# A change to a kernel

A Trainium2 kernel in raw Bass. Each change is traced through the code before it is run; then its result is given, and at the end why.

## The inputs

From the reference program:

~~~python
D_MODEL = 1024
BATCH = 1
SEQ = 256
DEPTH = 1
RW_HEAD_DIM = 64
RW_WIDTH = D_MODEL // 2
RW_HEADS = RW_WIDTH // RW_HEAD_DIM
RW_DECAY_RANK = 64
RW_ICLR_RANK = 64
RW_GATE_RANK = 128
RW_GN_EPS = 64e-5
RET_QK_DIM = 64
RET_QK_WIDTH = D_MODEL // 2
RET_HEADS = RET_QK_WIDTH // RET_QK_DIM
RET_V_DIM = 2 * RET_QK_DIM
RET_V_WIDTH = RET_HEADS * RET_V_DIM
RET_CHUNK = 128
ROPE_BASE = 10000.0
RET_GN_EPS = 1e-5
D_FF = 2816
CONV_WIDTH = 3
RMS_EPS = 1e-6
RW_SIZES = (RW_WIDTH, RW_WIDTH, RW_WIDTH, RW_DECAY_RANK, RW_ICLR_RANK, RW_GATE_RANK)
RET_SIZES = (RET_QK_WIDTH, RET_QK_WIDTH, RET_V_WIDTH, RET_V_WIDTH)
RW_COLS = sum(RW_SIZES)
RET_COLS = sum(RET_SIZES)
IN_SIZES = (RW_COLS, RET_COLS, D_MODEL, D_MODEL)
IN_COLS = sum(IN_SIZES)
DEPTH_2 = 2
N_A_LAYERS = DEPTH_2 // 2
N_B_LAYERS = DEPTH_2 - N_A_LAYERS
SSM_EXPAND = 2
D_INNER = SSM_EXPAND * D_MODEL
SSM_HEAD_DIM = 64
SSM_HEADS = D_INNER // SSM_HEAD_DIM
SSM_GROUPS = 4
SSM_HPG = SSM_HEADS // SSM_GROUPS
def setup_inputs(seed=0):
    out = dict(first_inputs(seed))
    for name, value in second_inputs(seed + 1).items():
        if name != "x":
            out[name + "_2"] = value
    return out
def setup_inputs(seed=0):
    import zlib
    import numpy as np
    out = dict(_drawn_inputs(seed))
    spreads = {}
    factors = {'rw_w2': 8.0,
     'rw_lnx_b': 8.0,
     'ffn_conv_b': 6.115,
     'ssm_conv_b_2': 3.968,
     'kv_norm_w_2': 8.0,
     'k_norm_w_2': 8.0,
     'attn_norm_w_2': 8.0,
     'q_norm_w_2': 8.0,
     'attn_sinks_2': 34.393,
     'ple_norm_w_2': 8.0}
    for name, (base, spread) in spreads.items():
        noise = np.random.default_rng([zlib.crc32(name.encode()), seed]).standard_normal(out[name].shape)
        drawn = base * np.exp(spread * noise) if base else spread * noise
        out[name] = jnp.asarray(drawn.astype(out[name].dtype))
    for name, factor in factors.items():
        out[name] = (out[name] * factor).astype(out[name].dtype)
    return out
~~~

## The kernel

This version passes the check below. Parts that the changes do not touch are left out, as marked.

~~~python
from contextlib import ExitStack
import numpy as np
import concourse.bass as bass
from concourse import mybir
F32 = mybir.dt.float32
F32R = mybir.dt.float32r
I32 = mybir.dt.int32
ALU = mybir.AluOpType
ACT = mybir.ActivationFunctionType
AX = mybir.AxisListType
P = 128
D = 1024
KT = D // P
T = 256
GAMMA = [1.0 - 2.0 ** (-5 - h) for h in range(8)]
LEVELS = 7
def constants():
# ... lines 18 to 35 left out
    where, at = {}, 0
    for n, a in parts.items():
        where[n] = (at, a.shape[1])
        at += a.shape[1]
    return where, np.concatenate([np.asarray(a, np.float32) for a in parts.values()], axis=1)
RW = (6, 2, 3, 0, 1, 4, 5)
def weight_units():
# ... lines 43 to 46 left out
    def rows(name, w, c0):
# ... lines 48 to 110 left out
def build(nc, io, out, where, ncols):
    ctx = ExitStack()
    with ctx:
# ... lines 114 to 116 left out
        def sem(name):
            if name not in sems:
                sems[name] = ctx.enter_context(nc.semaphore(name))
            return sems[name]
        consts = sb("consts", [P, ncols])
# ... lines 122 to 127 left out
        lora = sb("lora", [P, 2, 512])
        masks = nc.alloc_sbuf_tensor_at("masks", [P, 4, P], F32R, offset=lora_at)
# ... lines 130 to 139 left out
        def const(name):
            a, n = where[name]
            return consts[:, a:a + n]
        ident = const("ident")
# ... lines 144 to 189 left out
        ro = lora
# ... lines 191 to 197 left out
        cbm = postw[:, :].rearrange("p (a b) -> p a b", a=2)
        xs = ar(12288, 2, 2048)
        cacc = ar(22528, 4, T)
        xd = ar(16384, 2, 2048)
# ... lines 202 to 207 stand in the diff
        prow, pT = ar(2048, 2, T), two(2560, 3072, 2, T)
        psg = ar(3584, 2, 512)
        xT2 = two(20480, 22528, KT, T)
        kvr = ar(4096, 2, 512)
# ... lines 212 to 224 left out
        dtv, adt, acs = sm(200, 2, 32), sm(264, 2, 32), sm(328, 2, 32)
        tot, dte, eac = sm(392, 32), sm(424, 32), sm(456, 32)
        arow = sm(488, 32)
        dtT = lora[:, 1, 0:T]
        nacs = sm(136, 2, 32)
# ... lines 230 to 246 left out
        for g, parts in enumerate(STAGES):
            at = STAGE_AT[g]
            for name, r0, n in parts:
                colat[(name, r0)] = at
                at += n
        def pc(name, j, r0=0):
            a = colat[(name, r0)] + j
            return cols[:, a:a + 1]
        def pcs(name, n, r0=0):
            a = colat[(name, r0)]
# ... lines 257 to 266 left out
        index = {u[0]: n for n, u in enumerate(units)}
# ... lines 268 to 283 left out
        def take(pe, key, bank):
            if uses[bank]:
                pe.wait_ge(psum_emptied[bank], uses[bank])
            uses[bank] += 1
            use_of[key] = (bank, uses[bank])
            return PS[bank]
        def fill(ins, key):
            ins.then_inc(psum_full[use_of[key][0]], 1)
        def full(eng, key):
            bank, n = use_of[key]
            eng.wait_ge(psum_full[bank], n)
            return PS[bank]
        def empty(ins, key):
            ins.then_inc(psum_emptied[use_of[key][0]], 1)
        def emptied(eng, *keys):
            for key in keys:
                bank, n = use_of[key]
                eng.wait_ge(psum_emptied[bank], n)
# ... lines 302 to 304 left out
        STEPS = [(g, n, hf) for g in range(4) for n in range(2) for hf in range(2)]
        UNITS = [(n, u, o, gh) for u in range(2) for n in range(2) for o in range(2) for gh in range(n + 1)]
        HEADS = [4 if n == 0 else 2 for n, _, _, _ in UNITS]
        block = ctx.enter_context(nc.Block())
        @block.tensor
        def _(pe):
            mm = pe.matmul
            def turns(key, bank, ins):
                ps = take(pe, key, bank)
                for j, a in enumerate(ins):
                    m, n = a.shape
                    last = pe.transpose(ps[0:n, j * P:j * P + m], a, ident[0:m, 0:m])
                fill(last, key)
# ... lines 318 to 384 left out
            def rows(name, keys, banks, x, ready=None):
# ... lines 386 to 484 left out
            for n in range(2):
# ... lines 486 to 502 left out
                for k in range(1, LEVELS):
# ... lines 504 to 513 left out
                    for q in range(2):
                        emptied(pe, ("t1", n, k, q))
                        for key, a, b, bank in ((("x", n, k, q), invT, t1, 2 * q), (("xt", n, k, q), t1, invT, 2 * q + 1)):
# ... lines 517 to 519 left out
                            for e in range(4):
                                hd = 4 * q + e
# ... lines 522 to 534 left out
                for p in range(4):
                    if n:
                        mm(ps[:, P * p:P * p + P], zr[:, p, n, 0:P], s0[:, p, :], start=True, stop=False)
                    for o in range(2):
                        hd = 2 * p + o
# ... lines 540 to 552 left out
                for p in range(4):
                    if n:
                        mm(ps[:, P * p:P * p + P], zr[:, p, n, P:2 * P], s0[:, p, :], start=True, stop=False)
                    for o in range(2):
                        hd = 2 * p + o
# ... lines 558 to 570 left out
            def scores_of(n):
                for o in range(2):
# ... lines 573 to 577 left out
                    fill(last, ("s", n, o))
            def outputs_of(n):
# ... lines 580 to 582 left out
                for g in range(2):
                    ps = take(pe, ("o", n, g), 4 + g)
                    for e in range(2):
                        p = 2 * g + e
                        if n:
                            mm(ps[:, 256 * e:256 * e + 256], qT[:, p, P:2 * P], rst[:, p, :], start=True, stop=False)
                        for o in range(2):
                            hd = 2 * p + o
                            last = mm(ps[:, 256 * e + P * o:256 * e + P * o + P], sT[:, hd, :],
                                      vr[:, n, P * hd:P * hd + P], start=(n == 0), stop=(n == 0 or o == 1))
                    fill(last, ("o", n, g))
            emptied(pe, ("rv0", 0), ("rv1", 0), ("rv0", 1), ("rv1", 1))
            for g in range(2):
                ps = take(pe, ("R", g), g)
                for e in range(2):
                    p = 2 * g + e
                    last = mm(ps[:, 256 * e:256 * e + 256], kr[:, 0, P * p:P * p + P], vr[:, 0, 256 * p:256 * p + 256],
                              start=True, stop=True)
                fill(last, ("R", g))
# ... lines 602 to 611 left out
            for i in range(2):
                turns(("yT", i), 2 + i, [yrow[:, i, P * p:P * p + P] for p in range(4)])
            dense("yT")
            dense("end")
            def o_turns(i):
                pe.wait_ge(sem("o_rows"), i + 1)
                for q in range(2):
                    turns(("oT", i, q), 4 + 2 * i + q,
# ... lines 620 to 623 left out
            def m_turns(i):
                pe.wait_ge(sem("merged"), i + 1)
                for q in range(2):
                    turns(("mT", i, q), 2 * i + q, [mrow[:, i, P * (4 * q + j):P * (4 * q + j) + P] for j in range(4)])
# ... lines 628 to 638 left out
            for j in range(11):
                for v, name in enumerate("gv"):
# ... lines 641 to 646 left out
            def x_turns(q):
                pe.wait_ge(sem("xbc_ready"), 4 * q + 4)
                for i in range(2):
                    turns(("xsT", i, q), 4 + 2 * (q % 2) + i, [xbc[:, 4 * q + j, P * i:P * i + P] for j in range(4)])
            for j in range(12):
# ... lines 652 to 655 left out
                if j == 5:
                    ps = take(pe, ("dtT",), 4)
# ... lines 658 to 660 left out
                    fill(last, ("dtT",))
                    used("dt", key=("dtT",))
                if j == 6:
                    emptied(pe, ("dtT",))
                    turns(("dt",), 5, [dtT[0:32, P * i:P * i + P] for i in range(2)])
                if j == 9:
                    pe.wait_ge(sem("adt_ready"), 1)
                    ps = take(pe, ("ac",), 6)
# ... lines 669 to 674 stand in the diff
                if half == i == 0:
                    z_banks[j] = [take(pe, key, 2 * (j % 2) + m) for m, key in enumerate(z_keys(j))]
                w = unit(f"z{j}.{half}")
                for k in range(4):
                    last = mm3(z_banks[j][i][:, :], both(xT, every, 4 * half + k, slice(i * P, i * P + P)),
                               both(w, every, k, every), half + k == 0, half == 1 and k == 3)
                if half:
                    fill(last, z_keys(j)[i])
                if i:
                    used(f"z{j}.{half}", *((last,) if half == 0 else (None, z_keys(j)[1])))
# ... lines 685 to 700 stand in the diff
                for e in range(8):
                    hd = 8 * g + e
                    last = mm(ps[:, 64 * e:64 * e + 64], wT[:, n, e, :], xd[:, n, 64 * hd:64 * hd + 64],
                              start=True, stop=True)
                fill(last, ("yd", g, n))
            def carried(g):
                emptied(pe, ("sst", g))
                ps = take(pe, ("yo", g), 6)
                fill(mm(ps[:, :], xbc[:, 20 + g, P:2 * P], ss0[:, g, :], start=True, stop=True), ("yo", g))
            def group_turns(g, i):
                pe.wait_ge(sem("yg_rows"), 2 * g + i + 1)
                turns(("gT", g, i), 7, [xs[:, i, 512 * g + P * j:512 * g + P * j + P] for j in range(4)])
            out_banks = {}
            def out_tile(t, tiles=(0, 1)):
                g = t // 4
                if t == 0:
                    for i in range(2):
                        for f in range(2):
                            out_banks[i, f] = take(pe, ("so", i, f), 2 * i + f)
                w = unit(f"so{t // 2}")
                for i in tiles:
                    pe.wait_ge(sem("ygT_ready"), 2 * g + i + 1)
                    for f in range(2):
                        last = mm3(out_banks[i, f][:, :], both(ygT[g % 2], every, t % 4, slice(i * P, i * P + P)),
                                   both(w, every, t % 2, slice(512 * f, 512 * f + 512)), t == 0, t == 15)
                        if t == 15:
                            fill(last, ("so", i, f))
# ... lines 728 to 736 left out
            turns(("bR",), 5, [xbc[:, 16 + g, 0:P] for g in range(4)])
            z_piece(0, 1, 1)
            for n in range(2):
                ps = take(pe, ("cb", n), 6 + n)
                for g in range(4):
                    last = mm(ps[:, P * g:P * g + P], xbc[:, 16 + g, P * n:P * n + P], xbc[:, 20 + g, P * n:P * n + P],
                              start=True, stop=True)
                fill(last, ("cb", n))
# ... lines 745 to 748 left out
            states(0)
            states(1)
            z_piece(1, 1, 0)
# ... lines 752 to 760 stand in the diff
                if z % 4 == 2 and g:
                    group_turns(g - 1, 0)
                if z < 8:
                    z_piece(*GATES[z])
                else:
# ... lines 766 to 773 stand in the diff
                    carried(g)
            for t in range(8, 12):
                out_tile(t)
                if t == 9:
                    group_turns(3, 0)
            group_turns(3, 1)
            def embedding_turns(m):
                pe.wait_ge(sem("p_landed"), 16 * (m + 1))
                turns(("pT", m), 7, [prow[:, i, P * k:P * k + P] for k in range(2) for i in range(2)])
# ... lines 783 to 787 left out
            def embed(m):
# ... lines 789 to 792 left out
                for f in range(2):
                    for i in range(2):
                        ps = take(pe, ("pp", m, f, i), 4 + 2 * f + i)
# ... lines 796 to 798 left out
                        fill(last, ("pp", m, f, i))
# ... lines 800 to 810 left out
            rows("ain1", [("ain", 1, i) for i in range(2)], AIN[1], xT)
            ain_banks = {}
            def ain_piece(j, half, i):
                if half == 0:
                    ain_banks[j, i] = take(pe, ("ain", j, i), AIN[j][i])
# ... lines 816 to 819 left out
                if half:
                    fill(last, ("ain", j, i))
# ... lines 822 to 824 left out
            def ao_tile(t, i):
# ... lines 826 to 828 left out
                for f in range(2):
                    if t == 0:
                        fo_banks[i, f] = take(pe, ("fo", i, f), 2 * i + f)
                    last = mm3(fo_banks[i, f][:, :], both(aoT, every, t, slice(i * P, i * P + P)),
                               both(w, every, t % 2, slice(512 * f, 512 * f + 512)), t == 0, t == 7)
                    if t == 7:
                        fill(last, ("fo", i, f))
                if i and t % 2:
                    used(f"ao{t // 2}", *((last,) if t < 7 else (None, ("fo", 1, 1))))
            def query_turns(u):
                pe.wait_ge(sem("aq_rows"), u + 1)
                for i in range(2):
                    turns(("aqT", i, u), (0 if u else 4) + i, [aqr[:, i, 512 * u + P * g:512 * u + P * g + P] for g in range(4)])
            def out_turns(i, q, bank):
                pe.wait_ge(sem("ao_rows"), 2 * q + i + 1)
                turns(("aoT", i, q), bank, [ao[:, i, P * (4 * q + j):P * (4 * q + j) + P] for j in range(4)])
            def scores(z):
# ... lines 846 to 849 left out
                ps = take(pe, ("as", z), 4 + z % 2)
                hidden = masks[:, 3, :] if n == 0 else masks[:, 2:4, :].rearrange("p a b -> p (a b)")
                mm(ps[:, :].rearrange("p (a b) -> p a b", a=nh), masks[:, 0, :],
                   hidden.unsqueeze(1).broadcast_to([P, nh, w]), start=True, stop=False)
                for e in range(nh):
                    last = mm(ps[:, w * e:w * e + w], aqT[r, u, nh * gh * n + e, P * n:P * n + P], akT[r, u, 0:w],
                              start=False, stop=(e == nh - 1))
                fill(last, ("as", z))
            def exponentials_turned(z):
                emptied(pe, ("as", z))
                turns(("eT", z), 6, [asb[:, z % 2, P * j:P * j + P] for j in range(4)])
            def values(z):
                n, u, o, gh = UNITS[z]
                emptied(pe, ("eT", z))
                ps = take(pe, ("ao", z), 7)
                nh, kt_ = (4, 1) if n == 0 else (2, 2)
                for e in range(nh):
                    for s in range(kt_):
                        last = mm(ps[:, 65 * e:65 * e + 65], aeT[:, z % 2, P * (kt_ * e + s):P * (kt_ * e + s) + P],
                                  vv[:, s, 2 * u + o, :], start=(s == 0), stop=(s == kt_ - 1))
                fill(last, ("ao", z))
            def between_units(z):
                if z < 2:
                    ain_piece(2, 1, z)
                elif z < 6:
                    ain_piece(3, (z - 2) // 2, z % 2)
                else:
                    i, first = ((z - 6) // 2, 2 * (z % 2)) if z < 10 else (0, 4 + 2 * (z % 2))
# ... lines 878 to 883 stand in the diff
            ain_piece(2, 0, 1)
            emptied(pe, ("akT",))
            scores(0)
            scores(1)
# ... lines 888 to 907 left out
        def _(sp):
# ... lines 909 to 913 left out
            for n, (name, w, r0, nk, c0, width) in enumerate(units):
                if n == 2:
                    sp.dma_start(consts[:, P:ncols], io["table"][:, P:ncols]).then_inc(sem("consts_landed"), 16)
# ... lines 917 to 920 left out
                sp.dma_start(tiles(part(loaded, LOADS, n), n),
                             src[r0:r0 + nk * P, c0:c0 + width].rearrange("(k p) c -> p k c", p=P)) \
# ... lines 923 to 930 left out
        def _(pool):
            for g, parts in enumerate(STAGES):
                at = 0
                for name, r0, n in parts:
# ... lines 935 to 943 left out
                    pool.dma_start(stage[at:at + n, g, :], src[r0:r0 + n, :]).then_inc(sem(f"stage_landed{g}"), 16)
                    at += n
            pool.dma_start(lora[0:64, 0, :], io["rw_w2"][0]).then_inc(sem("lora_landed"), 16)
            pool.dma_start(lora[64:128, 0, :], io["rw_a2"][0]).then_inc(sem("lora_landed"), 16)
            pool.dma_start(lora[:, 1, :], io["rw_g2"][0]).then_inc(sem("lora_landed"), 16)
            def spread_row(dst, src, s):
                pool.dma_start(dst, src.partition_broadcast(P)).then_inc(sem(s), 16)
            spread_row(postw[:, :], io["norm_mix_post"][0], "postw_landed")
            for dst, src in ((qn, io["q_norm_w_2"][0]), (kn_, io["k_norm_w_2"]), (sinks, io["attn_sinks_2"][0]),
                             (dtb, io["ssm_dt_bias_2"][0]), (alog, io["ssm_a_log_2"][0]), (dsk_, io["ssm_d_2"][0])):
                spread_row(dst, src, "rowp_landed")
            for m, name in enumerate(["positions", "positions_2"]):
                pool.dma_start(posi[:, 2 * m:2 * m + 2], io[name].rearrange("o (i p) -> p (o i)", p=P),
                               allow_slow_non_contiguous=True).then_inc(sem("pos_landed"), 16)
            for n in range(2):
                for k in range(1, LEVELS):
                    if k == 1:
                        pool.wait_ge(sem("mats_ready"), 8 * (n + 1))
                    for q in range(2):
# ... lines 963 to 966 left out
                        pool.tensor_tensor(lk[:, 4 * q:4 * q + 4, :], mats[:, 4 * q:4 * q + 4, 0, :],
                                           const(f"off{k}").unsqueeze(1).broadcast_to([P, 4, P]), ALU.mult) \
                            .then_inc(sem("lk_ready"), 1)
            full(pool, ("o", 1, 0))
            full(pool, ("o", 1, 1))
# ... lines 972 to 977 stand in the diff
                    .then_inc(sem("p_landed"), 16)
        @block.scalar
        def _(act):
            chain = [0]
# ... lines 982 to 1009 left out
            def row_sums(n, i):
# ... lines 1011 to 1017 left out
                A(rstd[:, i:i + 1], ssq[:, i:i + 1], ACT.Sqrt, scale=1.0 / D, bias=eps6).then_inc(sem("root"), 1)
# ... lines 1019 to 1021 left out
            def post_sums(key, n, i):
# ... lines 1023 to 1026 left out
                A(halfsq[:, i:i + 1], ssq[:, z:z + 1], ACT.Identity, scale=1.0 / D, bias=eps6).then_inc(sem("post_half"), 1)
# ... lines 1028 to 1032 left out
                A(rstd[:, 2 + i:3 + i], ssq[:, z + 1:z + 2], ACT.Sqrt, scale=1.0 / D, bias=halfsq[:, i:i + 1]) \
# ... lines 1034 to 1039 left out
            def copy(dst, key, w=512, func=ACT.Copy, part_=P):
                ps = full(act, key)
                empty(A(dst, ps[0:part_, 0:w], func), key)
# ... lines 1043 to 1059 left out
            def dense_out(name, i):
                if name in ("rq", "rk"):
                    copy((qr if name == "rq" else kr)[:, i, :], (name, i))
                elif name[1] == "v":
                    f = int(name[2])
                    copy(vr[:, i, 512 * f:512 * f + 512], (name, i))
                elif name[1] == "g":
                    f = int(name[2])
                    copy(gr[:, i, 512 * f:512 * f + 512], (name, i), func=ACT.Silu)
# ... lines 1069 to 1072 left out
            for m, j in enumerate(RW):
# ... lines 1074 to 1103 left out
                if m == 6:
# ... lines 1105 to 1107 left out
                    A(ex3[:, :, :], cc[:, :, :], ACT.Exp, scale=K_DECAY).then_inc(sem("e_done"), 1)
                    full(act, ("ss",))
                    A(ex[:, :, :], ld[:, :, :], ACT.Exp, scale=K_DECAY).then_inc(sem("e_done"), 1)
                    act.wait_ge(sem("fcol_in"), 1)
                    A(fcol[:, :], fcol[:, :], ACT.Exp, scale=K_DECAY).then_inc(sem("f_done"), 1)
# ... lines 1113 to 1115 left out
            A(ex2[:, :, :], cc[:, :, :], ACT.Exp, scale=-K_DECAY).then_inc(sem("e_done"), 1)
# ... lines 1117 to 1122 left out
            for n in range(2):
# ... lines 1124 to 1139 left out
                copy(rhs[:], ("rhs", n))
                dense(("rhs", n))
                copy(sa[:], ("sa", n))
                dense(("sa", n))
                copy(yrow[:, n, :], ("y", n))
# ... lines 1145 to 1147 left out
            for n in range(2):
                for g in range(2):
                    copy(orow[:, n, 512 * g:512 * g + 512], ("o", n, g))
# ... lines 1151 to 1186 left out
            for j in range(11):
                for c in range(4):
# ... lines 1189 to 1196 left out
                    A(acc[:, j % 2, c, :], ps[:, 0:T], ACT.Identity, bias=fcb(ch), scale=fcw(2, ch)) \
# ... lines 1198 to 1206 left out
            def z_gate(j):
                for i in range(2):
                    copy(zrow[:, i, 512 * j:512 * j + 512], ("z", j, i), func=ACT.Silu)
# ... lines 1210 to 1213 left out
            def x_rows(q):
                for i in range(2):
                    copy(xs[:, i, 512 * q:512 * q + 512], ("xsT", i, q))
            for c in range(24):
# ... lines 1218 to 1221 left out
                    act.wait_ge(sem("xbc_ready"), c - 3)
                A(cacc[:, c % 4, :], ps[:, 0:T], ACT.Identity, bias=scb(c), scale=scw(3, c)).then_inc(sem("stap0"), 1)
                if c >= 1:
                    emptied(act, ("xbc", c - 1))
# ... lines 1226 to 1231 stand in the diff
                    act.wait_ge(sem("rowp_landed"), 96)
                    A(arow[:, :], alog, ACT.Exp)
                    act.wait_ge(sem("dt_in"), 1)
                    link(A(adt[:, :, :], adt[:, :, :], ACT.Exp))
                    A(adt[:, :, :], adt[:, :, :], ACT.Ln, bias=1.0).then_inc(sem("dt_log"), 1)
                if c == 22:
                    act.wait_ge(sem("dte_in"), 1)
                    A(dte[:, :], tot[:, :], ACT.Exp).then_inc(sem("dte_done"), 1)
                    A(eac[:, :], acs[:, 1, :], ACT.Exp).then_inc(sem("dte_done"), 1)
            emptied(act, ("xbc", 23))
            A(xbc[:, 23, :], cacc[:, 3, :], ACT.Silu).then_inc(sem("xbc_ready"), 1)
# ... lines 1243 to 1250 stand in the diff
                copy(ss0[:, g, :], ("sst", g))
            z_gate(1)
            SPLIT = {0: "z3.0", 3: "z3.1", 4: "so0", 7: "so1", 8: "so2", 11: "so3", 12: "so4", 15: "so5"}
            def group_squares(g, i):
# ... lines 1255 to 1257 left out
            def group_root(g):
                act.wait_ge(sem("yg_sq"), 2 * g + 2)
                A(var[:, :, g], mean[:, :, g], ACT.Sqrt, scale=1.0 / 512, bias=eps6).then_inc(sem("yg_root"), 1)
            def group_upper(g, i):
                if g >= 2 and i == 0:
                    act.wait_ge(*unit_done[index[f"so{2 * g - 3}"]])
                ps = full(act, ("gT", g, i))
                for j in range(4):
                    a = colat[("ssm_gnorm_w_2", 0)] + 4 * g + j
# ... lines 1267 to 1279 stand in the diff
                    split_to(SPLIT[z], -1)
                if z % 4 == 0 and g:
                    group_squares(g - 1, 0)
                if z % 4 == 1 and g:
# ... lines 1284 to 1360 left out
            def gates(u):
                for i in range(2):
                    copy(ag[:, i, 512 * u:512 * u + 512], ("ain", 2 + u, i), func=ACT.Silu)
            def exps(z):
                n, u, o, gh = UNITS[z]
                hd, w = 8 * u + 4 * o + 2 * gh, 512 // HEADS[z]
                act.wait_ge(sem("sub_ready"), z + 1)
                ps = full(act, ("as", z))
                for e in range(HEADS[z]):
                    ins = A(asb[:, z % 2, w * e:w * e + w], ps[:, w * e:w * e + w], ACT.Exp, bias=mx[:, z % 2, e:e + 1],
                            scale=rs8[:, n, hd + e:hd + e + 1])
                empty(ins, ("as", z))
                A(dsk[:, z, 0:HEADS[z]], dsk[:, z, 0:HEADS[z]], ACT.Exp).then_inc(sem("sink_exp"), 1)
# ... lines 1374 to 1405 left out
        def _(ve):
# ... lines 1407 to 1411 left out
            TT, TS, STT = ve.tensor_tensor, ve.tensor_scalar, ve.scalar_tensor_tensor
            mul, add, sub, mx_ = ALU.mult, ALU.add, ALU.subtract, ALU.max
            def bc(a, *shape):
                return a.broadcast_to(list(shape))
            def four(ps, a=4):
                return ps[:, :].rearrange("p (a b) -> p a b", a=a)
# ... lines 1418 to 1438 left out
            def row_scale(n, i):
                ve.wait_ge(sem("root"), 2 * n + i + 1)
                link(ve.reciprocal(rstd[:, i:i + 1], rstd[:, i:i + 1]))
                TS(hs[:, i, :], h[:, i, :], rstd[:, i:i + 1], None, mul).then_inc(sem("rows_scaled"), 1)
            def scale(n, i, x, w, r0=0):
                for q in range(2):
# ... lines 1445 to 1448 left out
                    TT(four(hs[:, i, 512 * q:512 * q + 512]), four(ps), bc(g.unsqueeze(2), P, 4, P), mul)                         .then_inc(sem("xT_scaled"), 1)
            def lower_rows(n, i, x):
                for q in range(2):
# ... lines 1452 to 1454 left out
                    TT(x[1][c], four(hs[:, i, 512 * q:512 * q + 512]), x[0][c].bitcast(F32), sub)                         .then_inc(sem("xT2_lower_ready" if x is xT2 else "xT_lower_ready"), 1)
# ... lines 1456 to 1458 left out
            def post_rows(key, m, i):
# ... lines 1460 to 1470 left out
                STT(out=h[:, i, :], in0=tmph[:, i, :], scalar=rstd[:, 2 + i:3 + i], in1=h[:, i, :], op0=mul, op1=add)                     .then_inc(sem("h_ready"), 1)
# ... lines 1472 to 1506 left out
            def angles():
# ... lines 1508 to 1523 left out
                TS(angn[:, :, :], angn[:, :, :], 3.1415925, -3.1415925, ALU.min, mx_).then_inc(sem("angles"), 1)
# ... lines 1525 to 1528 left out
            for m, j in enumerate(RW):
# ... lines 1530 to 1544 left out
                if m == 3:
# ... lines 1546 to 1565 left out
                    TT(fcol[:, :], fcol[:, :], cc[:, :, 127], add).then_inc(sem("fcol_in"), 1)
# ... lines 1567 to 1600 left out
            incl = const("incl")
# ... lines 1602 to 1624 left out
            for n in range(2):
# ... lines 1626 to 1638 left out
                TT(invT[:, :, :], mats[:, :, 0, :], bc(const("off0").unsqueeze(1), P, 8, P), mul).then_inc(sem("inv_masked"), 1)
                emptied(ve, ("L", n, 0), ("L", n, 1))
                ve.wait_ge(sem("inv_masked"), n + 1)
                TT(inv[:, :, :], inv[:, :, :], bc(ident.unsqueeze(1), P, 8, P), add).then_inc(sem("inv_halves"), 1)
                ve.wait_ge(sem("inv_halves"), n + 1)
                TT(invT[:, :, :], invT[:, :, :], bc(ident.unsqueeze(1), P, 8, P), add).then_inc(sem("inv_start"), 1)
# ... lines 1645 to 1679 left out
            def centre(x, sq, tiles, n, w, eps, count):
# ... lines 1681 to 1694 left out
                TS(var[:, both_, 0:n], var[:, both_, 0:n], 1.0 / w, eps, mul, add).then_inc(sem("gn_var"), 1)
# ... lines 1696 to 1708 left out
            for n in range(2):
                for o in range(2):
# ... lines 1711 to 1714 left out
                    for p in range(4):
                        hd = 2 * p + o
# ... lines 1717 to 1723 left out
            for i in range(2):
                TT(x[:, i, :, :], x[:, i, :, :], bc(rs8[:, i, 0:8].unsqueeze(2), P, 8, 64), mul).then_inc(sem("y_rows"), 1)
            dense("o")
            def output_norm(i):
# ... lines 1728 to 1730 left out
                link(TT(x[:, i, :, :], x[:, i, :, :], bc(rs8[:, i, 0:8].unsqueeze(2), P, 8, P), mul))
# ... lines 1732 to 1734 left out
            for i in range(2):
                ps = full(ve, ("yT", i))
                for p in range(4):
                    ins = TS(yrw[:, p, P * i:P * i + P], ps[:, P * p:P * p + P], pc("rw_lnx_w", p), pc("rw_lnx_b", p),
                             mul, add)
                empty(ins, ("yT", i))
            emptied(ve, ("yT", 0), ("yT", 1))
            link(TT(yrw[:, :, :], yrw[:, :, :], v_, add))
# ... lines 1743 to 1748 left out
            TT(yrwT[1][:, :, :], yrw[:, :, :], yrwT[0][:, :, :].bitcast(F32), sub).then_inc(sem("yrwT_ready"), 1)
# ... lines 1750 to 1768 left out
            def merge(i):
# ... lines 1770 to 1774 left out
                TT(mrow[:, i, :], mrow[:, i, :], mtmp.rearrange("p a b -> p (a b)"), add).then_inc(sem("merged"), 1)
# ... lines 1776 to 1786 left out
            def weighed_angles():
                ve.wait_ge(sem("rowp_landed"), 96)
                for tabs, w in ((slice(0, 2), kn_), (slice(2, 4), qn)):
                    n2 = slice(2, 4)
                    link(TT(cosd[:, tabs, :], cosd[:, n2, :], bc(w.unsqueeze(1), P, 2, 64), mul))
                    link(TT(sind[:, tabs, 0:32], sind[:, n2, 0:32], bc(w[:, 32:64].unsqueeze(1), P, 2, 32), mul))
                    link(TT(sind[:, tabs, 32:64], sind[:, n2, 32:64], bc(w[:, 0:32].unsqueeze(1), P, 2, 32), mul))
            weighed_angles()
            def act_lower(j):
                for c in range(2):
                    ve.wait_ge(sem("actT_upper"), 2 * j + c + 1)
                    TT(actT[1][:, 2 * j + c, :], acc[:, j % 2, c, :], actT[0][:, 2 * j + c, :].bitcast(F32), sub) \
                        .then_inc(sem("act_ready"), 1)
            for j in range(11):
                b = j % 2
                for c in range(4):
# ... lines 1803 to 1809 left out
                    for tap in (1, 0):
                        sft = 2 - tap
                        a = acc[:, b, c, sft:T]
                        ins = STT(out=a, in0=ps[:, 0:T - sft], scalar=fcw(tap, ch), in1=a, op0=mul, op1=add)
# ... lines 1814 to 1818 left out
                    emptied(ve, ("up", j, c + 2))
                    TT(acc[:, b, c, :], acc[:, b, c, :], acc[:, b, 2 + c, :], mul).then_inc(sem("act_product"), 1)
            act_lower(10)
            split_to("dn10")
# ... lines 1823 to 1832 stand in the diff
                ve.wait_ge(sem("rowp_landed"), 96)
                d2 = ps[:, 0:T].rearrange("p (a b) -> p a b", a=2)[:, :, 0:32]
                empty(TT(dtv[:, :, :], d2, bc(dtb.unsqueeze(1), P, 2, 32), add), ("dt",))
                emptied(ve, ("dt",))
                link(TS(acs[:, :, :], dtv[:, :, :], -1.0, None, mul))
                TT(adt[:, :, :], dtv[:, :, :], acs[:, :, :], ALU.min).then_inc(sem("dt_in"), 1)
                link(TS(dtv[:, :, :], dtv[:, :, :], 0.0, None, mx_))
            def step_logs():
                ve.wait_ge(sem("dt_log"), 1)
                link(TT(dtv[:, :, :], dtv[:, :, :], adt[:, :, :], add))
                link(TS(arow, arow, -1.0, None, mul))
                TT(adt[:, :, :], dtv[:, :, :], bc(arow.unsqueeze(1), P, 2, 32), mul).then_inc(sem("adt_ready"), 1)
            def step_sums():
                ps = full(ve, ("ac",))
                v = ps[:, 0:64].rearrange("p (a b) -> p a b", a=2)
                link(ve.tensor_copy(acs[:, :, :], v))
                link(TS(nacs[:, :, :], v, -1.0, None, mul))
                empty(TT(tot, ps[:, 64:96], acs[:, 0, :], sub), ("ac",))
                emptied(ve, ("ac",))
                ve.nop().then_inc(sem("dte_in"), 1)
            for c in range(24):
# ... lines 1854 to 1857 left out
                for sft in (1, 2, 3):
                    a = cacc[:, c % 4, sft:T]
                    ins = STT(out=a, in0=ps[:, 0:T - sft], scalar=scw(3 - sft, c), in1=a, op0=mul, op1=add)
# ... lines 1861 to 1871 left out
            def step_rows(i):
                emptied(ve, *[("xsT", i, q) for q in range(4)])
                TT(hv(xd[:, i, :]), hv(xs[:, i, :]), bc(dtv[:, i, :].unsqueeze(2), P, 32, 64), mul) \
                    .then_inc(sem("xd_ready"), 1)
            def skip_rows(i):
                TT(hv(xs[:, i, :]), hv(xs[:, i, :]), bc(dsk_.unsqueeze(2), P, 32, 64), mul).then_inc(sem("skipped"), 1)
# ... lines 1878 to 1880 left out
            TT(hv(xdd[:]), hv(xd[:, 0, :]), bc(dte.unsqueeze(2), P, 32, 64), mul).then_inc(sem("xd_ready"), 1)
            split_to("z0.1", 2)
            step_rows(1)
            ve.wait_ge(sem("xd_ready"), 3)
            skip_rows(0)
            split_to("z1.0", 2)
            skip_rows(1)
# ... lines 1888 to 1902 stand in the diff
                if g < 2:
                    ins = TT(xs[:, i, c], xs[:, i, c], zrow[:, i, c], mul)
                else:
                    ins = STT(out=xs[:, i, c], in0=xs[:, i, c], scalar=0.5, in1=zrow[:, i, c], op0=mul, op1=mul)
                ins.then_inc(sem("yz_ready"), 1)
            def gate_rows(j):
                for i in range(2):
# ... lines 1910 to 1912 left out
                    empty(STT(out=zrow[:, i, c], in0=zrow[:, i, c], scalar=1.0, in1=ps[:, :], op0=add, op1=mul), ("z", j, i))
            def join_diagonal(g, n):
                c = slice(512 * g, 512 * g + 512)
                ps = full(ve, ("yd", g, n))
                empty(TT(xs[:, n, c], xs[:, n, c], ps[:, :], add), ("yd", g, n))
                emptied(ve, ("yd", g, n))
            def scale_carried(g):
                e8 = lambda a: a.rearrange("p (a b) -> p a b", a=8)
                ps = full(ve, ("yo", g))
                empty(TT(e8(xdd[:, 512 * g:512 * g + 512]), e8(ps[:, :]),
                         bc(eac[:, 8 * g:8 * g + 8].unsqueeze(2), P, 8, 64), mul), ("yo", g))
            def join_carried(g):
                c = slice(512 * g, 512 * g + 512)
                emptied(ve, ("yo", g))
                link(TT(xs[:, 1, c], xs[:, 1, c], xdd[:, c], add))
            def group_scale(g):
                ve.wait_ge(sem("yg_root"), g + 1)
                link(ve.reciprocal(var[:, :, g], var[:, :, g]))
                for i in range(2):
                    c = slice(512 * g, 512 * g + 512)
                    TS(xs[:, i, c], xs[:, i, c], var[:, i, g:g + 1], None, mul).then_inc(sem("yg_rows"), 1)
            def group_lower(g, i):
                ve.wait_ge(sem("yg_upper"), 8 * g + 4 * i + 4)
                ps = full(ve, ("gT", g, i))
                for j in range(4):
                    a = colat[("ssm_gnorm_w_2", 0)] + 4 * g + j
                    c = (slice(None), j, slice(P * i, P * i + P))
                    ins = STT(out=ygT[g % 2][1][c], in0=ps[:, P * j:P * j + P], scalar=cols[:, a:a + 1],
                              in1=ygT[g % 2][0][c].bitcast(F32), op0=mul, op1=sub)
# ... lines 1942 to 1944 left out
            for z, (g, n, hf) in enumerate(STEPS):
# ... lines 1946 to 1973 left out
            def embedding_lower(m):
# ... lines 1975 to 1977 left out
                empty(TT(pT[1][:, :, :], four(ps, 2), pT[0][:, :, :].bitcast(F32), sub), ("pT", m))
            split_to("so6")
            split_to("so7")
            def plain_join(key, i):
                for f in range(2):
                    c = slice(512 * f, 512 * f + 512)
                    ps = full(ve, (key, i, f))
                    empty(TT(h[:, i, c], h[:, i, c], ps[:, :], add), (key, i, f))
                emptied(ve, (key, i, 0), (key, i, 1))
                ve.nop().then_inc(sem("h_ready"), 1)
            def embed(m):
# ... lines 1989 to 2001 left out
                for f in range(2):
                    if f == 0:
                        split_to(f"pg{m}0.1")
                    for i in range(2):
# ... lines 2006 to 2012 left out
                        TT(h[:, i, c], h[:, i, c], tmph[:, i, c], add).then_inc(sem("out_ready") if m else sem("ple_joined"), 1)
# ... lines 2014 to 2035 left out
            def head_sums(sq, heads_, count, done, scale_):
# ... lines 2037 to 2040 left out
                TS(var[:, :, heads_], var[:, :, heads_], scale_ / 64, scale_ * 1e-6, mul, add).then_inc(sem("hn_in"), 1)
# ... lines 2042 to 2044 left out
            def key_rows():
# ... lines 2046 to 2051 left out
                for i in range(2):
                    c = slice(512, 768)
                    link(rope_products(heads(kvr[:, i, 0:256], 4), 4, i, heads(at1[:, i, c], 4), heads(at2[:, i, c], 4)))
                    TT(akr[:, i, :], at1[:, i, c], at2[:, i, c], add).then_inc(sem("ak_tiles"), 1)
                ve.wait_ge(sem("ak_tiles"), 2)
                ve.nop().then_inc(sem("ak_rows"), 1)
            def query_rope(u, i):
# ... lines 2059 to 2065 left out
                for o in range(2):
                    TT(dst[:, o, :, :], src[0][:, o, :, :], src[1][:, o, :, :], add).then_inc(sem("aq_parts"), 1)
# ... lines 2068 to 2085 left out
            def softmax_in(z):
                n, u, o, gh = UNITS[z]
                nh, w = (4, P) if n == 0 else (2, 2 * P)
                hd = 8 * u + 4 * o + 2 * gh
# ... lines 2090 to 2094 left out
                TT(dsk[:, z, 0:nh], sinks[:, hd:hd + nh], m, add).then_inc(sem("sub_ready"), 1)
            def softmax_out(z):
                n, u, o, gh = UNITS[z]
                nh = 4 if n == 0 else 2
                hd = 8 * u + 4 * o + 2 * gh
# ... lines 2100 to 2146 left out
def kernel(**inputs):
# ... lines 2148 to 2150 left out
    where, table = constants()
# ... lines 2152 to 2160 left out
~~~

## The check

Each version is built for the chip and then run in the instruction-level simulator with its race detector on. The run must end, and the outputs must be finite and agree with the reference within bounds. A version can fail by a data race, a semaphore race, a deadlock, NaN or inf, wrong values, a read of memory that it has not written, or a refusal by the build. The simulator fills memory that was never written with NaN and refuses most reads of bytes that still belong to an earlier tile.

## Change 1, to the kernel above

~~~diff
--- before.py
+++ after.py
@@ -202,6 +202,10 @@
         xdd = ar(20480, 2048)
         wT = ar(22528, 2, 8, P)
         eT2 = ar(24576, 2, 512)
+        off_at = where["off0"][0]
+        decay = [eT2[:, 0, :], eT2[:, 1, :], consts[:, off_at:off_at + 512], consts[:, off_at + 512:off_at + 1024]]
+        head_rows = nc.dram_tensor("head_rows", (64, P), F32, kind="Internal").ap()
+        acT = lora[0:64, 1, T:T + P]
         bR = ar(25600, 512)
         ss0 = ar(0, 4, 512)
         ygT = [two(6144 + 2048 * b, 7168 + 2048 * b, 4, T) for b in range(2)]
@@ -669,6 +673,9 @@
                     for n in range(2):
                         mm(ps[:, 32 * n:32 * n + 32], const("incl"), adt[:, n, :], start=True, stop=True)
                     fill(mm(ps[:, 64:96], const("ones"), adt[:, 0, :], start=True, stop=True), ("ac",))
+                if j == 10:
+                    pe.wait_ge(sem("dte_in"), 1)
+                    turns(("acT",), 4, [acs.rearrange("p a b -> p (a b)")])
             z_keys = lambda j: [("z", j, i) for i in range(2)]
             z_banks = {}
             def z_piece(j, half, i):
@@ -685,16 +692,6 @@
             def states(g):
                 ps = take(pe, ("sst", g), 4 + g % 2)
                 fill(mm(ps[:, :], bR[:, P * g:P * g + P], xdd[:, 512 * g:512 * g + 512], start=True, stop=True), ("sst", g))
-            def spread(z):
-                g, n, hf = STEPS[z]
-                ps = take(pe, ("bc", z), 4 + z % 2)
-                mm(ps[:, :].rearrange("p (a b) -> p a b", a=4), masks[:, 0, :],
-                   masks[:, 1, :].unsqueeze(1).broadcast_to([P, 4, P]), start=True, stop=False)
-                for e in range(4):
-                    hd = 8 * g + 4 * hf + e
-                    last = mm(ps[:, P * e:P * e + P], adt[:, n, hd:hd + 1].to_broadcast([P, P]), const("incl"),
-                              start=False, stop=(e == 3))
-                fill(last, ("bc", z))
             def diagonal(g, n):
                 pe.wait_ge(sem("wT_ready"), 4 * g + 2 * n + 2)
                 ps = take(pe, ("yd", g, n), 6 + n)
@@ -752,9 +749,6 @@
             states(2)
             states(3)
             z_piece(1, 1, 1)
-            pe.wait_ge(sem("masks_ready"), 1)
-            spread(0)
-            spread(1)
             pe.wait_ge(sem("xd_ready"), 3)
             GATES = [(j, half, i) for j in (2, 3) for half in range(2) for i in range(2)]
             for z, (g, n, hf) in enumerate(STEPS):
@@ -766,8 +760,6 @@
                     out_tile(z - 8)
                 if z % 4 == 2 and g:
                     group_turns(g - 1, 1)
-                if z + 2 < 16:
-                    spread(z + 2)
                 if hf:
                     diagonal(g, n)
                 if z % 4 == 2:
@@ -878,6 +870,7 @@
                     for t in (first, first + 1):
                         ao_tile(t, i)
             pe.wait_ge(sem("ak_rows"), 1)
+            pe.wait_ge(sem("masks_ready"), 1)
             turns(("akT",), 6, [akr[:, i, P * u:P * u + P] for u in range(2) for i in range(2)])
             ain_piece(2, 0, 0)
             query_turns(0)
@@ -972,6 +965,14 @@
             pool.dma_start(h[:, :, :], io["x"].rearrange("o (i p) d -> p (o i) d", p=P)).then_inc(sem("x_again"), 16)
             pool.wait_ge(sem("h_ready"), 2)
             spread_row(postw[:, :], io["norm_ffn_post"][0], "postw_landed")
+            emptied(pool, ("acT",))
+            pool.dma_start(head_rows, acT).then_inc(sem("head_rows_written"), 16)
+            pool.wait_ge(sem("head_rows_written"), 16)
+            for z, (g, n, hf) in enumerate(STEPS):
+                r0 = 32 * n + 8 * g + 4 * hf
+                if z >= 4:
+                    pool.wait_ge(sem("wT_ready"), z - 3)
+                spread_row(decay[z % 4], head_rows[r0:r0 + 4, :].rearrange("a b -> (a b)"), f"decay_landed{z % 4}")
             for m in range(2):
                 pool.wait_ge(sem("h_ready" if m else "yz_ready"), 8)
                 pool.dma_start(prow[:, :, :], io["p_2"][m].rearrange("o (i p) c -> p (o i) c", p=P)) \
@@ -1226,6 +1227,8 @@
                     A(xbc[:, c - 1, :], cacc[:, (c - 1) % 4, :], ACT.Silu).then_inc(sem("xbc_ready"), 1)
                 if c == 11:
                     copy(dtT[0:32, :], ("dtT",), T, part_=32)
+                if c == 23:
+                    copy(acT, ("acT",), P, part_=64)
                 if c in (9, 13, 17, 22):
                     x_rows((c - 9) // 4)
                 if c == 15:
@@ -1243,8 +1246,6 @@
             split_to("z0.0", 2)
             copy(bR[:], ("bR",))
             z_gate(0)
-            for n in range(2):
-                copy(cbm[:, n, :], ("cb", n))
             split_to("z0.1", 2)
             split_to("z1.0", 2)
             for g in range(4):
@@ -1267,13 +1268,11 @@
                     A(ygT[g % 2][0][:, j, P * i:P * i + P], ps[:, P * j:P * j + P], ACT.Identity,
                       scale=cols[:, a:a + 1]).then_inc(sem("yg_upper"), 1)
             for z, (g, n, hf) in enumerate(STEPS):
-                ps = full(act, ("bc", z))
-                if z >= 2:
-                    act.wait_ge(sem("wT_ready"), z - 1)
+                act.wait_ge(sem(f"decay_landed{z % 4}"), 16 * (z // 4 + 1))
                 for e in range(4):
                     hd = 8 * g + 4 * hf + e
-                    ins = A(eT2[:, z % 2, P * e:P * e + P], ps[:, P * e:P * e + P], ACT.Exp, bias=nacs[:, n, hd:hd + 1])
-                empty(ins, ("bc", z))
+                    c = slice(P * e, P * e + P)
+                    A(decay[z % 4][:, c], decay[z % 4][:, c], ACT.Exp, bias=nacs[:, n, hd:hd + 1]).then_inc(sem("decays"), 1)
                 if z in (4, 7):
                     z_tanh(2 if z == 4 else 3)
                 if z in SPLIT:
@@ -1823,10 +1822,9 @@
             post_norm("dn", 2, 2, "ssm_norm_w_2")
             split_to("dn10", 2)
             ve.tensor_copy(masks[:, 0, :], ident).then_inc(sem("mask_parts"), 1)
-            TS(masks[:, 1, :], const("incl"), 1.0, 2.0 ** 100, sub, mul).then_inc(sem("mask_parts"), 1)
             TS(masks[:, 2, :], const("strict"), 1.0, 2.0 ** 100, sub, mul).then_inc(sem("mask_parts"), 1)
             TS(masks[:, 3, :], const("strict"), -(2.0 ** 100), None, mul).then_inc(sem("mask_parts"), 1)
-            ve.wait_ge(sem("mask_parts"), 4)
+            ve.wait_ge(sem("mask_parts"), 3)
             ve.nop().then_inc(sem("masks_ready"), 1)
             def step_sizes():
                 ps = full(ve, ("dt",))
@@ -1888,15 +1886,19 @@
             ve.wait_ge(sem("skipped"), 2)
             for g in range(4):
                 full(ve, ("sst", g))
+            for n in range(2):
+                ps = full(ve, ("cb", n))
+                empty(TT(cbm[:, n, :].rearrange("p (a b) -> p a b", a=4), four(ps), bc(const("incl").unsqueeze(1), P, 4, P), mul),
+                      ("cb", n))
             emptied(ve, ("cb", 0), ("cb", 1))
             SPLIT = {0: "z3.0", 3: "z3.1", 4: "so0", 7: "so1", 8: "so2", 11: "so3", 12: "so4", 15: "so5"}
             def weigh(z):
                 g, n, hf = STEPS[z]
-                emptied(ve, ("bc", z))
+                ve.wait_ge(sem("decays"), 4 * z + 4)
                 if g:
                     full(ve, ("yd", g - 1, n))
-                TT(wT[:, n, 4 * hf:4 * hf + 4, :], eT2[:, z % 2, :].rearrange("p (a b) -> p a b", a=4),
-                   bc(cbm[:, n, P * g:P * g + P].unsqueeze(1), P, 4, P), mul).then_inc(sem("wT_ready"), 1)
+                STT(out=wT[:, n, 4 * hf:4 * hf + 4, :], in0=decay[z % 4].rearrange("p (a b) -> p a b", a=4), scalar=1.0,
+                    in1=bc(cbm[:, n, P * g:P * g + P].unsqueeze(1), P, 4, P), op0=ALU.min, op1=mul).then_inc(sem("wT_ready"), 1)
             def gated(g, i):
                 c = slice(512 * g, 512 * g + 512)
                 emptied(ve, ("z", g, i))
~~~

### Trace

1. The hunks in order.
 - Names: `decay` has four [P,512] slots, two in `eT2` and two in `consts` from `off_at`. It adds DRAM `head_rows` (64,128) and `acT = lora[0:64, 1, 256:384]`.
 - PE, `j == 10`: waits `dte_in` and transposes `acs` into bank 4 under key `("acT",)`.
 - PE: `spread` and its calls go, so banks 4 and 5 lose their `bc` uses. The `masks_ready` wait moves to just before the `akT` turns.
 - Pool: stores `acT` to `head_rows`, then issues sixteen broadcast loads on `decay_landed0..3`.
 - ACT: copies `acT` at `c == 23`, drops the `cbm` copies, and exponentiates `decay` in place, incrementing `decays`.
 - DVE: `masks[:, 1, :]` goes and `mask_parts` is waited at 3. `cbm` becomes cb times `incl`. `weigh` becomes min with 1.0, then mul.

2. Transpose shape. `acs.rearrange("p a b -> p (a b)")` is [128,64], so `turns` writes `ps[0:64, 0:128]` with `ident[0:128,0:128]`. `copy(acT, ("acT",), P, part_=64)` reads the same 64 by 128 words. Row 32n+hd holds the cumulative sum of head hd in chunk n. Pool takes `r0 = 32*n + 8*g + 4*hf`: z=0 gives rows 0..3; z=6, (1,1,0), gives 40..43; z=15, (3,1,1), gives 60..63. These match `hd = 8*g+4*hf+e`. Closed.

3. Is `acs` complete when PE reads it? `step_sums` puts `link` on the copy of `acs` and on `nacs`, and raises `dte_in` by a nop after `emptied(ve, ("ac",))`. ACT reads the same `acs` for `eac` behind the same semaphore. PE waits `dte_in` at 1 before the transpose. Ordered.

4. Can the `j == 10` wait deadlock? `ac` is filled at `j == 9`, after convolution columns up to 19 if each j makes two. ACT takes `dte_in` at `c == 22`. The DVE iteration that calls `step_sums` is in omitted lines. At c of 21 or less there is no cycle; at 22 PE would stop before producing that column. The printed lines do not establish a cycle.

5. Bank 4 history. `x_turns(2)` takes bank 4 for `("xsT",0,2)`, and ACT empties it in `x_rows(2)` at `c == 17`. The `acT` take waits for that. ACT empties `acT` at `c == 23`, and `states(0)` takes bank 4 afterwards under the counted wait. Nothing ACT needs before `c == 23` waits on `states(0)`. Closed.

6. Where does `acT` lie? `masks` is [P,4,P], 512 words at `lora_at`, so it covers `lora[:, 0, :]`. `dtT` is `lora[:, 1, 0:256]`; `acT` starts at 256. Disjoint. The earlier `ro` use belongs to the first mixer, long before this point.

7. DRAM round trip. Pool waits `emptied(pool, ("acT",))`, stores 64 by 128 words, waits `head_rows_written` at 16, then loads. The Trainium skill's DMA page says same-queue placement does not order two DMAs and the full completion count does; this code waits for that count. Closed by `pool.wait_ge(sem("head_rows_written"), 16)`.

8. Slot reuse. At z=4 Pool waits `wT_ready` 1, so `weigh(0)` has read slot 0. At z=9 it waits 6, covering `weigh(5)` on slot 1. At z=15 it waits 12, covering `weigh(11)` on slot 3. The ACT exponentials precede each `weigh` through `decays`.

9. Semaphore counts. Each slot has four DMAs, and ACT waits 16, 32, 48, 64. The second DMA on a slot is issued only after the first was waited on, exponentiated and weighed, so no two in flight share a semaphore. `decays` rises by 4 per step, and DVE waits 4 at z=0, 32 at z=7, 64 at z=15. One engine makes all the increments. No ambiguity.

10. First writes to the slots. `eT2` occupies arena words 24576..25600. `wT` ends at 24576, `bR` starts at 25600 and `cacc` ends at 23552. The DMA starts after ACT `c == 23`, when the printed second-half tenants do not cover that range. Omitted lines hold the other views.

11. `consts` slots. They span 1024 columns from `off0`. `off0`..`off6` at 128 columns each account for 896; the block in the last 128 columns is in the omitted table. Is a live constant hit? The later printed reads are `ident`, at the front because `consts[:, P:ncols]` is loaded separately, and `incl`, in the new `cbm`. Whether `incl` follows `off6` cannot be read here. The off blocks were read by Pool and DVE in the first mixer; Pool later waits on `("o",1,*)`, beyond those readers. No printed fault.

12. Moving `cbm` to DVE. `cbm` views `postw`, whose last reader there is the DVE `post_norm("dn", ...)`; the write comes after it on the same engine, behind the DVE's own wait on `post_weighed`, which covers those reads. The landing of `norm_ffn_post` was a precondition of that read. The product has one PSUM input, `four(ps)`, and one SBUF input, `incl`: legal for VectorE. `emptied(ve, ("cb",0), ("cb",1))` waits for completion before `weigh` reads it.

13. Does later emptying of cb lock PE? DVE now waits all four `sst` before it empties banks 6 and 7. Between the cb fills and `states(3)` the printed PE uses are banks 2 and 3 for z pieces and 4, 5 for states. ACT empties `sst` without waiting on cb. First reuse of banks 6 and 7 is in the STEPS loop. No cycle.

14. ACT and Pool in the loop. ACT at z needs `weigh(z-4)`, where earlier it needed `weigh(z-2)`, so the dependence is looser. Pool's `prow` loads now follow all spreads; they need `wT_ready` at most 12, and weighing never waits for `prow`. Closed.

15. Masks. `scores` reads `masks[:, 0]`, `[:, 3]` and `[:, 2:4]`; slot 1 has no printed reader left. Three increments meet `wait_ge(sem("mask_parts"), 3)`, and PE waits `masks_ready` before `scores(0)`.

16. Values. Before, entry (s,l) was exp(acs[l]-acs[s]), with a -2^100 term where `incl` is 0. Now those entries are exponentiated unmasked. `adt` is step size times `-exp(alog)`, so acs falls along the chunk: the kept entries are at most 1 and pass the min. A dropped entry has a positive exponent, is clamped to 1 and meets a 0 in `cbm`, giving 0. The result is equal.

17. Can the unclamped exponential overflow? With l<s the exponent is a sum of up to 127 step magnitudes; past about 88, fp32 gives inf before the min. `op0=ALU.min` returns 1.0 from inf, so no 0 times inf arises. The draws of `ssm_a_log_2` and `ssm_dt_bias_2` are not printed, and the check's stated demand is on outputs. The risk remains open for an inf on the way, not for the product.

18. Operands of the new STT. Both are SBUF from partition 0, [P,4,P], one immediate scalar and output `wT`. The write to `wT` over old `cacc` is ordered: cb needs all of `xbc`, and DVE waited on cb. PE reads of `wT` are guarded by `full(ve, ("yd", g-1, n))`.

19. Weighing. No certain fault appears. The riskiest new access is the in-place refill of `decay`, closed by `pool.wait_ge(sem("wT_ready"), z - 3)`. Residual doubts, in order, are an intermediate inf from unmasked exponents, the unseen last 128 columns of the constant slot, and the place of `step_sums`. The forecast is a pass.

Verdict before the run: it passes the check (chance of passing: 66 in 100).

### Result

The version produced NaN or inf.

~~~text
NonfiniteError: dt.float32@arena_set+24576:[[26128, 128], [1, 128]]_acted has 1449 nonfinite elements, 8.843994140625%
~~~

## Trying a fix

Step 17 found this. The view at 24576, row pitch 26128, 128 columns, is the first head's quarter of `decay[0]`, or `eT2[:, 0, :]`, as written by ScalarE's `ACT.Exp`. Its 1449 nonfinite elements of 16384 are the 8.84 percent; the later `ALU.min` cannot excuse them.

~~~diff
--- before.py
+++ after.py
@@ -1273,5 +1273,6 @@
                     hd = 8 * g + 4 * hf + e
                     c = slice(P * e, P * e + P)
-                    A(decay[z % 4][:, c], decay[z % 4][:, c], ACT.Exp, bias=nacs[:, n, hd:hd + 1]).then_inc(sem("decays"), 1)
+                    link(A(decay[z % 4][:, c], decay[z % 4][:, c], ACT.Relu, scale=-1.0, bias=acs[:, n, hd:hd + 1]))
+                    A(decay[z % 4][:, c], decay[z % 4][:, c], ACT.Exp, scale=-1.0).then_inc(sem("decays"), 1)
                 if z in (4, 7):
                     z_tanh(2 if z == 4 else 3)
~~~

`ACT.Relu` forms max(acs[s] - acs[l], 0), so the negated argument of `ACT.Exp` is never positive and kept entries are unchanged. `link` orders the in-place pair on ScalarE, and `decays` still rises by 4 per step. The new risks are that a left-out view reuses `acs` during the loop, and that a fault in the last `consts` block or in later slot reuse now shows. Both look unlikely, so a pass is expected. Chance of passing: 77 in 100.

The patched version passed the check.

The run confirms that no nonfinite result is left, that the outputs hold and that reading `acs` in the loop is safe, which the forecast could only guess from left-out lines; the patched version was not run on a chip. The patch cures the fault and keeps the whole change. It adds four linked `ACT.Relu` per step on ScalarE. The write of `nacs` has no printed reader left.

## Why change 1 failed

The deciding rule is the check's and the message's: an activation's result must be finite, though a later instruction clamps it. Before the change, `spread` added `masks[:, 1, :]`, -2^100 at the dropped entries, ahead of the exponential. By the code's arithmetic min(inf, 1) times 0 is 0, so a chip would likely get right values (not run); the checker objects.

The trace in hindsight. Step 17 found the place and then let it go. It rested on "the check's stated demand is on outputs" and on the min returning 1.0. The check lists NaN or inf as a failure apart from wrong values, so a harmless product did not close the step. The forecast of a pass in step 19 rests on the same reading and is false.

What was assumed is that the exponents stay small or that a clamped inf is tolerated. The printed code gave a warning against the first: the removed `spread` masked ahead of the exponential, and the unmasked sum can run over 127 steps. Removing it left only the size of the decays as a bound, and no printed line limits that size.

Step 16 is right about the product that reaches `wT`; it does not ask what the exponential leaves before the min. The other doubts in step 19, the last 128 columns of the constant slots and the place of `step_sums`, belong to lines that the patched version keeps, and it passed with them.

To carry over. When a mask is moved from before an exponential to after it, bound the exponent at the entries to be dropped: this check rejects a nonfinite result of the activation itself, even if the next instruction clamps it.
